# A change to a kernel

A Trainium2 kernel in raw Bass. Each change is traced through the code before it is run; then its result is given, and at the end why.

## The inputs

From the reference program:

~~~python
D_MODEL = 1024
BATCH = 1
SEQ = 128
DEPTH = 2
DEC_BATCH = 1
DEC_SEQ = 512
PAST_LEN = 128
GRID_W = 64
HEAD_DIM = 64
ATT_HEADS = 8
ATT_KV = 2
ATT_GROUP = ATT_HEADS // ATT_KV
WIN_HEADS = 8
WIN_KV = 2
WIN_GROUP = WIN_HEADS // WIN_KV
WINDOW = 128
Q_BLOCK = 128
ML_HEADS = 4
ML_DK = 64
ML_DV = 128
ML_CHUNK = 128
BRANCH_W = 512
N_BRANCH = 3
ROPE_THETA = 10000.0
AXIS_DIM = HEAD_DIM // 2
LN_EPS = 1e-6
RMS_EPS = 1e-6
F32 = jnp.float32
SPLIT_SIZES = (
    ATT_HEADS * HEAD_DIM, ATT_KV * HEAD_DIM, ATT_KV * HEAD_DIM, BRANCH_W,
    ML_HEADS * ML_DK, ML_HEADS * ML_DK, ML_HEADS * ML_DV, ML_HEADS * ML_DV,
    4 * ML_HEADS, BRANCH_W,
    WIN_HEADS * HEAD_DIM, WIN_KV * HEAD_DIM, WIN_KV * HEAD_DIM, BRANCH_W,
    N_BRANCH * D_MODEL,
)
N_IN = sum(SPLIT_SIZES)
kernel_name = 'hybrid_diffusion_prefix_trunk'
_drawn_inputs = setup_inputs
def setup_inputs(seed: int = 0) -> dict:
    key = jax.random.key(seed)
    ks = jax.random.split(key, 21)
    D = D_MODEL
    beta = (8.0 * DEPTH) ** -0.25
    def nrm(k, shape, scale=1.0):
        return jax.random.normal(k, shape, F32) * scale
    gate_bias_base = jnp.array([0.0, 3.0, 0.0, 3.0], F32)[None, :, None]
    return {
        'x_prompt': nrm(ks[0], (BATCH, SEQ, D)),
        'x_sample': nrm(ks[1], (DEC_BATCH, DEC_SEQ, D)),
        'cache_attn_k': nrm(ks[2], (DEC_BATCH, DEPTH, ATT_KV, PAST_LEN, HEAD_DIM)),
        'cache_attn_v': nrm(ks[3], (DEC_BATCH, DEPTH, ATT_KV, PAST_LEN, HEAD_DIM)),
        'cache_win_k': nrm(ks[4], (DEC_BATCH, DEPTH, WIN_KV, PAST_LEN, HEAD_DIM)),
        'cache_win_v': nrm(ks[5], (DEC_BATCH, DEPTH, WIN_KV, PAST_LEN, HEAD_DIM)),
        'state_mlstm_C': nrm(ks[6], (DEC_BATCH, DEPTH, 2, ML_HEADS, ML_DV, ML_DK), 0.1),
        'state_mlstm_n': nrm(ks[7], (DEC_BATCH, DEPTH, 2, ML_HEADS, ML_DK), 0.3),
        'state_mlstm_m': nrm(ks[8], (DEC_BATCH, DEPTH, 2, ML_HEADS)),
        'c': nrm(ks[9], (DEC_BATCH, D)),
        'c_ctx': nrm(ks[10], (D,)),
        'w_mod': nrm(ks[11], (DEPTH, D, 3 * D), 0.5 * D ** -0.5),
        'b_mod': nrm(ks[12], (DEPTH, 3 * D), 0.02),
        'w_in': nrm(ks[13], (DEPTH, D, N_IN), D ** -0.5),
        'qk_gain': 1.0 + nrm(ks[14], (DEPTH, 2, HEAD_DIM), 0.02),
        'sink_logit': nrm(ks[15], (DEPTH, WIN_KV, WIN_GROUP), 0.5),
        'mlstm_gate_bias': gate_bias_base + nrm(ks[16], (DEPTH, 4, ML_HEADS), 0.1),
        'w_branch': nrm(ks[17], (DEPTH, N_BRANCH, BRANCH_W, D), BRANCH_W ** -0.5),
        'w_out': nrm(ks[18], (DEPTH, D, D), beta * D ** -0.5),
        'ln_gain': 1.0 + nrm(ks[19], (DEPTH, D), 0.02),
        'ln_bias': nrm(ks[20], (DEPTH, D), 0.02),
    }
def setup_inputs(seed=0):
    import zlib
    import numpy as np
    out = dict(_drawn_inputs(seed))
    spreads = {}
    factors = {'cache_attn_k': 8.0,
     'cache_attn_v': 8.0,
     'cache_win_k': 8.0,
     'cache_win_v': 8.0,
     'state_mlstm_C': 8.0,
     'state_mlstm_n': 7.556,
     'state_mlstm_m': 7.739,
     'qk_gain': 2.736,
     'sink_logit': 64.0}
    for name, (base, spread) in spreads.items():
        noise = np.random.default_rng([zlib.crc32(name.encode()), seed]).standard_normal(out[name].shape)
        drawn = base * np.exp(spread * noise) if base else spread * noise
        out[name] = jnp.asarray(drawn.astype(out[name].dtype))
    for name, factor in factors.items():
        out[name] = (out[name] * factor).astype(out[name].dtype)
    return out
~~~

## The kernel

This version passes the check below. Parts that the changes do not touch are left out, as marked.

~~~python
from contextlib import ExitStack
import concourse.bass as bass
from concourse import mybir
F32 = mybir.dt.float32
F32R = mybir.dt.float32r
BF16 = mybir.dt.bfloat16
ALU = mybir.AluOpType
ACT = mybir.ActivationFunctionType
AX = mybir.AxisListType
P = 128
DEPTH = 2
D = 1024
KD = D // P
LT = 4
T = LT + 1
TOK = T * P
HD = 64
NH = 8
KV = 2
MH = 4
DV = 128
BW = 512
HALF = 512
# ... lines 24 to 29 left out
COL_C = COL_B_GATES + 4 * MH + BW
COL_G = COL_C + NH * HD + 2 * KV * HD + BW
BRANCH = {"A": 0, "B": 1, "C": 2}
# ... lines 33 to 40 left out
    for what, at in (("GB", (0, 1, 2, 4, 6, 8, 10, 12, 14, 16)), ("W", (3, 5, 7, 9)), ("CX", (12, 14)),
                     ("CS", (11, 13, 15, 16, 17, 18))):
# ... lines 43 to 63 left out
class Pieces:
    def __init__(self):
        self.items = []
        self.first = {}
        self.at = {}
        self.chunk = {}
        self.last = {}
        self.inner = []
        self.loaded = []
        self.splits = []
        self.order = {}
        self.by_act = {}
        self.slot = {}
        self.before = {}
        self.holder = {}
        self.turn = 0
    def add(self, layer, key, matrix, blocks, *columns, slots=None, of=None, by_act=False, last=T - 1,
            part=None):
        self.first.setdefault((layer, key), len(self.items))
        self.chunk[key] = blocks // 2
        part = range(blocks // 2) if part is None else part
        for i in part:
            k = 2 * i
            p = len(self.items)
            self.at.setdefault((layer, key), []).append(p)
            same = [q for q in range(p) if (self.items[q][0] == "mod") == (matrix == "mod")]
            self.inner.append(sum(q not in self.last for q in same) if matrix != "mod" else len(same))
            self.loaded.append(16 * len(columns) + (self.loaded[p - 3] if p >= 3 else 0))
            if matrix != "mod":
                self.order[p] = len(self.splits)
                self.splits.append(p)
                name = slots[i] if slots else None
                if name is None:
                    name = ("w0", "w1")[self.turn % 2]
                    self.turn += 1
                self.slot[p] = name
                self.before[p] = self.holder.get(name)
                self.holder[name] = p
            if by_act:
                self.by_act[p] = len(self.by_act)
            self.items.append((matrix, layer if of is None else of, k, columns))
        if matrix != "mod" and part[-1] == blocks // 2 - 1:
            self.last[len(self.items) - 1] = (layer, (*key, last))
class PsumPlan:
# ... lines 108 to 110 left out
        self.use = {}
        self.rolling = 0
        self.layer = 0
    def take(self, key, *banks):
        key = (self.layer, key)
        before = sorted({self.last[b] for b in banks if self.last[b]})
        lead = banks[0]
        self.count[lead] += 1
        for b in banks:
            self.last[b] = (lead, self.count[lead])
        self.use[key] = (lead, self.count[lead], before)
    def roll(self, key):
        self.take(key, self.rolling % 8)
        self.rolling += 1
    def roll_pair(self, key):
# ... lines 126 to 133 stand in the diff
Z_SLOTS = ("T1", "T2", "w0", "w1")
Z_STEPS = [(c, i) for two in ((0, 1), (2, 3)) for part in ((0, 1), (2, 3)) for c in two for i in part]
# ... lines 136 to 147 left out
def plan_program():
    pieces, psum = Pieces(), PsumPlan()
    for l in range(DEPTH):
        psum.layer = l
# ... lines 152 to 165 stand in the diff
    kv_columns = [(base + NH * HD, 2 * KV * HD) for base in (COL_A, COL_C)]
    if l == 0:
        add(("kv",), "in", KD, *kv_columns)
        add(("A", "q"), "in", KD, (COL_A, HALF))
# ... lines 170 to 192 left out
        psum.rolling = 1
    for br in MERGE_ORDER:
        if br != "B":
            base = COL_A if br == "A" else COL_C
            for name, col in (("q", 0), ("z", NH * HD + 2 * KV * HD)):
# ... lines 198 to 200 left out
                add((br, name), "in", KD, (base + col, HALF), slots=Z_SLOTS if z else None,
                    by_act=z and br == "A", last=3 if z else T - 1)
# ... lines 203 to 208 stand in the diff
                for n, (c, i) in enumerate(Z_STEPS):
                    if i == 0:
                        b = Z_BANKS[c] ^ other if Z_BANKS[c] < 4 else Z_BANKS[c]
                        psum.take((br, "z", c), b, b + 1)
                    if n in turns:
# ... lines 214 to 226 stand in the diff
                if s == 1:
                    psum.take((br, "qT", LT), *((6, 7) if br == "A" else (4, 5)))
                if s == NL:
                    psum.take((br, "Sctx"), *((0, 1) if br == "A" else (6, 7)))
                p = s - PT_AFTER
                if 0 <= p < NL:
# ... lines 233 to 244 stand in the diff
                    psum.roll(("B", "gates", 1))
                elif name == "T":
                    for t in range(T):
                        psum.roll(("B", "qkT", t))
                    psum.roll(("B", "C0T"))
# ... lines 250 to 264 left out
            for c in range(T):
                if c + 1 < T:
                    psum.take(("B", "ST", c + 1), *((0, 1) if c == 0 else (4, 5) if c % 2 == 0 else (6, 7)))
                for d in range(2):
                    b = 4 if (c, d) == (0, 0) else 2 * d
                    psum.take(("B", "ND", c, d), b, b + 1)
# ... lines 271 to 289 stand in the diff
    for t in range(T):
        if t < 3:
            psum.roll_pair(("mT", t))
    for hf in range(2):
        add(("out", hf), "out", KD, (hf * HALF, HALF), slots=OUT_SLOTS[hf])
    for n, (hf, tiles) in enumerate(out_calls(l)):
# ... lines 296 to 304 left out
def trunk_kernel(nc, x_prompt, x_sample, cache_attn_k, cache_attn_v, cache_win_k, cache_win_v,
# ... lines 306 to 309 left out
    pieces, psum = plan_program()
    NP = len(pieces.items)
    ctx = ExitStack()
    with ctx:
        ctx.enter_context(nc.allow_non_contiguous_dma(reason="states and columns of a few elements"))
        place = [0]
        base = nc.sbuf_base + (-nc.sbuf_base) % 64
        def at(name, shape, dt, offset):
            return nc.alloc_sbuf_tensor_at(name, shape, dt, offset=base + offset)
# ... lines 319 to 334 left out
        raw = fixed("raw", [P, 3, 2, HALF], F32)
        gate_at = place[0]
        gate_bc = fixed("gate_bc", [P, 2, D], F32)
# ... lines 338 to 391 left out
        arena = place[0]
# ... lines 393 to 409 left out
        pT = at("pT", [P, 2, T, 4, P], F32, arena + 23040)
        ks = at("ks", [P, T + 1, KV, 2, 2, HD], F32, arena + 79360)
        prc = at("prc", [P, NH, P], F32, arena + 79360)
        pTc = at("pTc", [P, NH, P], F32, arena + 83456)
        rtmp = at("rtmp", [P, 640], F32, arena + 41472)
# ... lines 415 to 420 stand in the diff
        zo = at("zo", [P, T, HALF], F32, arena + 10336)
        hs = at("hs", [P, T, HALF], F32, arena + 20576)
        kw = at("kw", [P, 8, MH * HD], F32, arena + 20576)
        kTm = at("kTm", [P, 2, TOK], F32, arena + 30816)
        qTm = at("qTm", [P, 2, TOK], F32, arena + 35936)
# ... lines 426 to 438 left out
        raw_in = [sem(f"raw_in{i}") for i in range(3)]
        raw_used = sem("raw_used")
        mod_used = sem("mod_used")
# ... lines 442 to 444 left out
        mod_in = [sem(f"mod_in{i}") for i in range(16)]
# ... lines 446 to 497 left out
        stored = each("stored")
# ... lines 499 to 504 left out
        def use(key, layer=None):
            return psum.use[here[0] if layer is None else layer, key]
        def wait_full(eng, key, layer=None):
            lead, n, _ = use(key, layer)
            eng.wait_ge(bank_full[lead], n)
        def wait_done(eng, key, layer=None):
            lead, n, _ = use(key, layer)
            eng.wait_ge(bank_done[lead], n)
        def bank_of(key):
            return use(key)[0]
        def full(key):
            return bank_full[bank_of(key)], 1
        def done(key):
            return bank_done[bank_of(key)], 1
        def bank(key, second=0):
            return pb[:, bank_of(key) + second, :]
# ... lines 521 to 526 left out
        def wait_piece(eng, p):
# ... lines 528 to 536 left out
            matrix = pieces.items[p][0]
# ... lines 538 to 546 left out
            elif name == "T" and p >= pieces.first[l, ("C", "z")]:
                wait_done(eng, ("A", "BR", 1, T - 1), l)
            elif name == "T" and l == 0:
                wait_full(eng, ("mod", 3), 0)
# ... lines 551 to 559 left out
        def _(sp):
            for t in range(2):
                sp.dma_start(xh[:, t, :], x_sample[0, tile_cols(t), :]).then_inc(x_in[t], 16)
            sp.dma_start(crow[0:KD, 0, :], c.rearrange("a (k p) -> (a k) p", p=P)).then_inc(c_in, 16)
            sp.dma_start(crow[KD:2 * KD, 0, :], c_ctx.rearrange("(k p) -> k p", p=P)).then_inc(c_in, 16)
            sp.dma_start(ident[:, :], consts[:, 0:P]).then_inc(c_in, 16)
            sp.wait_ge(init_pool, 4)
            for ll in range(DEPTH):
                sp.dma_start(bmod[32 * ll:32 * ll + 24, :], b_mod[ll].rearrange("(j p) -> j p", p=P)).then_inc(bmod_in, 16)
            for l in range(DEPTH):
                here[0] = l
                def of_layer(ap, pattern, ll=None, **k):
                    ll = l if ll is None else ll
                    return ap[ll:ll + 1].rearrange(pattern, **k)
                def load_stage(n, parts=range(2)):
                    for i in range(4):
                        for part in parts:
                            src = w_mod[0, 2 * i * P:(2 * i + 2) * P, part * D + n * 256:part * D + (n + 1) * 256]
                            sp.dma_start(stage[4 * n + i][:, :, part * 256:(part + 1) * 256],
# ... lines 579 to 594 stand in the diff
                        else:
                            src = w_branch[ll, matrix[1], rows, col:col + width]
# ... lines 597 to 602 stand in the diff
                    else:
                        wait_done(sp, ("kv", LT))
                    for which, out in ((0, k_out), (1, v_out)):
                        sp.dma_start(of_layer(out[0], "a v s d -> s (a v) d"),
                                     (kvt, kv2)[i][:, LT, which, :].rearrange("s (v d) -> s v d", v=KV))\
                            .then_inc(stored[l], 16)
                def load_small(ll):
                    for i, (k, v) in enumerate(((cache_attn_k, cache_attn_v), (cache_win_k, cache_win_v))):
                        for j, a in enumerate((k, v)):
                            sp.dma_start(cached[:, i, j, :].rearrange("s (v d) -> s v d", v=KV),
                                         of_layer(a[0], "a v s d -> s (a v) d", ll)).then_inc(small_in[ll], 16)
                    sp.dma_start(C0[:, :, :, :].rearrange("v a h d -> v (a h) d"),
                                 of_layer(state_C[0], "l a h v d -> v (l a h) d", ll)).then_inc(small_in[ll], 16)
                    for d in range(2):
                        sp.dma_start(n0[:, d, :], state_n[0, ll:ll + 1, d].rearrange(
                            "l (j e) d -> (l e d) j", e=2)).then_inc(small_in[ll], 16)
                        sp.dma_start(mcol[ROW0[d]:ROW0[d] + MH, 3 * d:3 * d + 1],
                                     state_m[0, ll:ll + 1, d].rearrange("l h -> h l")).then_inc(small_in[ll], 16)
                        for g in range(2):
                            r = 64 * g + ROW0[d]
                            sp.dma_start(gbias[r:r + MH, 0:1],
                                         gate_bias[ll:ll + 1, 2 * d + g].rearrange("l h -> h l"))\
                                .then_inc(small_in[ll], 16)
                    sp.dma_start(gains[:, :, :].rearrange("p a d -> p (a d)"),
                                 of_layer(qk_gain, "l a d -> l (a d)", ll).to_broadcast([P, 2 * HD])).then_inc(small_in[ll], 16)
                    sp.dma_start(sink[:, 0, :],
                                 of_layer(sink_logit, "l v g -> l (v g)", ll).to_broadcast([P, NH])).then_inc(small_in[ll], 16)
                    sp.dma_start(gwraw[:, :, :], w_in[ll:ll + 1, :, COL_B_GATES:COL_B_GATES + 4 * MH]
                                 .rearrange("l (k p) n -> p (l k) n", p=P)).then_inc(small_in[ll], 16)
# ... lines 632 to 641 left out
                for p in range(pieces.first[l, ("kv",)] + (3 if l == 0 else 0),
# ... lines 643 to 647 left out
                    if p == pieces.first[l, ("B", "G", 0)] + 3:
                        for d in range(2):
                            wait_done(sp, ("B", "CX", d))
                            sp.dma_start(of_layer(new_C[0], "l a h v d -> l a v h d")[0, d],
                                         co[:, d, 0:256].rearrange("v (h d) -> v h d", h=MH)).then_inc(stored[l], 16)
                            sp.dma_start(new_n[0, l:l + 1, d].rearrange("l h d -> l (h d)"),
                                         co[0:1, d, 256:512]).then_inc(stored[l], 16)
                            sp.dma_start(new_m[0, l:l + 1, d].rearrange("l h -> h l"),
                                         mcol[ROW0[d]:ROW0[d] + MH, 5:6]).then_inc(stored[l], 16)
                    if p == pieces.first[l, ("out", 0)]:
# ... lines 658 to 662 left out
                            src = (x_prompt, y_prompt)[l][0, :, :] if t == LT else (x_sample, y_sample)[l][0, tile_cols(t), :]
                            sp.dma_start(xh[:, t, :], src).then_inc(late_in[l], 16)
# ... lines 665 to 670 stand in the diff
            for t in range(T):
                sp.wait_ge(x1_ready[DEPTH - 1], t + 1)
# ... lines 673 to 677 left out
            sp.dma_start(y_prompt[0, :, HALF:D], xh[:, LT, HALF:D]).then_inc(out_stored, 16)
            for l in range(DEPTH):
                sp.wait_ge(stored[l], 16 * 10)
            sp.wait_ge(out_stored, 16 * (T + 1))
        @block.gpsimd
        def _(pool):
# ... lines 684 to 692 left out
            def split(p):
                nonlocal copies
                width = sum(w for _, w in pieces.items[p][3])
# ... lines 696 to 699 left out
                else:
                    copies += 1
                    pool.tensor_copy(hi, raw[:, p % 3, :, 0:width]).then_inc(raw_hi, 1)
# ... lines 703 to 706 left out
            def chunk(l, *key):
                first = pieces.first[l, key]
# ... lines 709 to 776 left out
        def _(pe):
# ... lines 778 to 785 left out
            for l in range(DEPTH):
                here[0] = l
                def acquire(key):
                    for lead, n in use(key)[2]:
                        pe.wait_ge(bank_done[lead], n)
                def modulation(b, k, src, last=False):
                    for q in range(4):
                        mm = pe.matmul(pb[32 * q:32 * q + 32, b, 0:P], csil[:, k, :], src[:, tile_cols(q)],
                                       start=(k == 0), stop=last)
                    return mm
                def modulation_bias(b, ll, blocks, last=True):
                    for q, block in enumerate(blocks):
                        r = 32 * ll + block
                        mm = pe.matmul(pb[32 * q:32 * q + 32, b, 0:P], ident[0:56, r:r + 1].to_broadcast([56, 32]),
                                       bmod[0:56, :], start=False, stop=last)
                    return mm
# ... lines 802 to 816 left out
                def turn_chunk(key, n):
                    acquire(key)
                    pe.transpose(pb[:, bank_of(key), P:2 * P], mrow[:, n % 2, :], ident[:, :]).then_inc(*full(key))
                def product(chunk, lhs, keys, width=HALF, tiles=range(T), part=None, by_tile=False, tile_ready=None,
                            block_ready=None, after=None):
                    at, count = pieces.at[here[0], chunk], pieces.chunk[chunk]
                    part = range(count) if part is None else part
# ... lines 824 to 851 left out
                def y_lhs(a, k, t):
                    return yT[:, a, k, tile_cols(t)]
                def project(chunk, lhs=act_lhs, **how):
                    product(chunk, lhs, {t: (*chunk, t) for t in range(T)}, **how)
# ... lines 856 to 866 left out
                def turn_start(n):
# ... lines 868 to 874 left out
                    mm.then_inc(*full(key))
# ... lines 876 to 886 left out
                if l == 0:
# ... lines 888 to 901 left out
                    for n in range(4):
                        project(("kv",), part=(n,), block_ready=lambda k: pe.wait_ge(u_ready[0], k + 1),
                                after=next_quarter)
                    project(("A", "q"))
                def gates():
# ... lines 907 to 942 stand in the diff
                            transpose_blocks((br, "kT", t), lambda i: ks[:, t, i // 2, i % 2, :, :]
# ... lines 944 to 948 left out
                    def gate_path():
                        first, turns = pieces.first[l, (br, "z")], z_turns(l, br)
                        for n, (c, i) in enumerate(Z_STEPS):
                            p, key = first + i, (br, "z", c)
                            if p not in split_seen:
                                pe.wait_ge(raw_used, pieces.order[p] + 1)
# ... lines 955 to 965 left out
                            if i == 3:
                                mm.then_inc(*full(key))
# ... lines 968 to 1047 left out
                    def values(v):
                        g, part = v // 4, v % 4
# ... lines 1050 to 1080 left out
                        if part == 2:
                            mm.then_inc(*(full(key) if hh else (pv_group[l], 1)))
                    for s in range(STEPS[br]):
# ... lines 1084 to 1086 left out
                            turned("qT", LT)
                        if s == NL:
# ... lines 1089 to 1096 stand in the diff
                        if (i, t) == (0, T - 1):
# ... lines 1098 to 1105 stand in the diff
                def mlstm():
                    w = DV + 1
                    project(("B", "qk"))
                    pe.wait_ge(gw_ready[l], 1)
                    for i, cs in enumerate((slice(0, TOK // 2), slice(TOK // 2, TOK))):
# ... lines 1111 to 1116 left out
                        mm.then_inc(*full(("B", "gates", i)))
# ... lines 1118 to 1120 left out
                        transpose_blocks(("B", "qkT", t), lambda i: tokqk[:, t, i // 2, tile_cols(i % 2)], 4)
# ... lines 1122 to 1124 left out
                    def columns():
# ... lines 1126 to 1128 left out
                        for t in range(T):
# ... lines 1130 to 1133 left out
                            if t == LT - 1:
                                mm.then_inc(*full(("B", "cols")))
# ... lines 1136 to 1213 left out
                    def outputs(c, d):
# ... lines 1215 to 1239 left out
                        mm.then_inc(*full(key))
# ... lines 1241 to 1250 left out
                            transpose_blocks(("B", "yT", c), lambda n: hs[:, ORDER[c], tile_cols(n)], 4)
                def merged_turned(t):
                    pe.wait_ge(merged_ready[l], t + 1)
                    transpose_blocks(("mT", t), lambda i: merged[:, t, tile_cols(i)], KD)
                def turn_merged(i, t):
                    if i == BW // P // 2 - 1 and t >= 3:
# ... lines 1257 to 1271 stand in the diff
                        merged_turned(3)
                        merged_turned(4)
                def turn_next(t):
                    pe.wait_ge(xn_ready[here[0]], t + 1)
                    transpose_blocks(("xT", t), lambda i: xn[:, tile_cols(i)], KD)
# ... lines 1277 to 1284 left out
                for n, (hf, tiles) in enumerate(calls):
                    project(("out", hf), tiles=tiles, tile_ready=(lambda t: wait_done(pe, ("mT", t))) if hf == 0 else None,
                            after=others_turned if n == 0 else first_turned if n == len(calls) - 1 else None)
                if l + 1 == DEPTH:
                    first = pieces.first[l, ("out", 1)]
                    for part in range(2):
# ... lines 1291 to 1298 left out
                        mm.then_inc(*full(key))
# ... lines 1300 to 1305 left out
                        project(("A", "q"), tiles=(t,), by_tile=True)
        @block.scalar
        def _(act):
# ... lines 1309 to 1321 left out
            for l in range(DEPTH):
# ... lines 1323 to 1369 left out
                def attention(br):
# ... lines 1371 to 1479 left out
                    def evacuate_PT(s):
# ... lines 1481 to 1491 left out
                        if br == "A":
# ... lines 1493 to 1498 left out
                            act.copy(dst[:, 0:LT, :], src).then_inc(*done(key))
                        else:
                            wait_full(act, key)
                            i0 = SLOT[blocks[0]] - (t >= 2)
                            act.copy(dst[:, i0:i0 + len(blocks), :], src[:, 0:len(blocks), :]).then_inc(*done(key))
                    for s in range(STEPS[br]):
# ... lines 1505 to 1519 left out
                        if 0 < v <= NL and v % (2 * LT) == 0:
                            j = v // (2 * LT) - 1
                            wait_done(act, (br, "O", j))
                            act.copy(yT[:, 0, j, 0:HALF], ytmp[:, :]).then_inc(y_hi[l], 1)
                    evacuate_context()
# ... lines 1525 to 1537 stand in the diff
                        act.copy(tokqk[:, t, 0, :], src[:, 0:256])
                        act.mul(tokqk[:, t, 1, :], src[:, 256:512], SCALE).then_inc(*done(("B", "qk", t)))
# ... lines 1540 to 1547 left out
                    for t in range(T):
# ... lines 1549 to 1551 left out
                        act.copy(kTm[:, :, tile_cols(t)], src[:, 1]).then_inc(*done(("B", "qkT", t)))
                    act.wait_ge(rows_dve[l], 2)
                    act.copy(RX[0:GR, :], rg[0:GR, :]).then_inc(rx_hi[l], 1)
# ... lines 1555 to 1558 left out
                    act.copy(R1X[0:GR, :], r1[0:GR, 0:HALF]).then_inc(rx_hi[l], 1)
# ... lines 1560 to 1600 left out
                        act.copy(yT[:, 0, :, tile_cols(ORDER[c])], bank(("B", "yT", c)).rearrange("p (j q) -> p j q", j=4))\
# ... lines 1602 to 1681 left out
        def _(dve):
# ... lines 1683 to 1699 left out
            for l in range(DEPTH):
# ... lines 1701 to 1710 left out
                def take_row(key, n):
                    wait_full(dve, key)
                    dve.tensor_copy(mrow[:, n % 2, :], pb[:, bank_of(key), 0:P]).then_inc(*done(key))
                def take_columns(key, c):
                    wait_full(dve, key)
                    src = pb[:, bank_of(key), P:2 * P].rearrange("p (q r) -> p q r", r=32)[:, :, 0:2]
                    dst = modc[:, 4 * c:4 * c + 4, :]
                    if c < 2:
                        ins = dve.tensor_copy(dst, src)
                    else:
                        ins = dve.tensor_scalar(dst, src, 1.0, None, ALU.add)
                    ins.then_inc(*done(key))
# ... lines 1723 to 1871 left out
                def attention(br):
# ... lines 1873 to 1892 left out
                    else:
# ... lines 1894 to 1896 left out
                        k_path(br)
                        k_lo(br)
# ... lines 1899 to 1905 stand in the diff
                        q_lo(br, 1)
# ... lines 1907 to 1926 left out
                    def normalise_context():
                        wait_done(dve, (br, "Sctx"))
# ... lines 1929 to 1983 left out
                    def gate_out(j):
# ... lines 1985 to 1988 left out
                        dve.scalar_tensor_tensor(out=ytmp[:, :], in0=bank(key), scalar=0.5, in1=zT[:, j, 0:HALF],
                                                 op0=ALU.mult, op1=ALU.mult).then_inc(*done(key))
                    def y_lo(j):
                        dve.wait_ge(y_hi[l], bi * T + j + 1)
# ... lines 1993 to 2019 stand in the diff
                            maximum_context()
                        if s == NL + PV_AFTER[br] + 1:
                            normalise_context()
                        if 2 < v <= NL + 2 and (v - 2) % (2 * LT) == 0:
# ... lines 2024 to 2029 stand in the diff
                    for d in range(2):
# ... lines 2031 to 2034 left out
                    for d in range(2):
                        for g in range(2):
                            o = 64 * g + ROW0[d]
                            ins = dve.tensor_tensor(gw[:, 1, :, o:o + MH],
# ... lines 2039 to 2045 stand in the diff
                    dve.memset(rb[0:GR, :], 0.0)
                    step(dve.memset(rg[0:GR, :], 0.0))
                    for i, cs in enumerate((slice(0, TOK // 2), slice(TOK // 2, TOK))):
                        wait_full(dve, ("B", "gates", i))
                        b, n = bank_of(("B", "gates", i)), cs.stop - cs.start
                        dve.tensor_scalar(rw[0:GR, cs], pb[0:GR, b, 0:n], gbias[0:GR, 0:1], None, ALU.add)
                        dve.tensor_scalar(rf[0:GR, cs], pb[64:64 + GR, b, 0:n], gbias[64:64 + GR, 0:1], None,
                                          ALU.add).then_inc(*done(("B", "gates", i)))
                    wait_done(dve, ("B", "gates", 1))
# ... lines 2055 to 2096 left out
                    dve.tensor_copy(CT[:, :, 0, :, 0:DV], bank(("B", "C0T")).rearrange("p (a j v) -> p a j v", a=2, j=2))\
# ... lines 2098 to 2149 left out
                        dve.scalar_tensor_tensor(out=z, in0=z, scalar=1.0, in1=bank(("B", "z", t)),
                                                 op0=ALU.add, op1=ALU.mult).then_inc(*done(("B", "z", t)))
# ... lines 2152 to 2211 left out
                    dve.wait_ge(stored[l], 16 * (4 + 6))
# ... lines 2213 to 2215 left out
                        dve.tensor_tensor(yT[:, 1, :, cs], bank(("B", "yT", c)).rearrange("p (j q) -> p j q", j=4),
                                          yT[:, 0, :, cs].bitcast(F32), ALU.subtract).then_inc(*done(("B", "yT", c)))
# ... lines 2218 to 2222 left out
                for bi, br in enumerate(MERGE_ORDER):
                    if br == "B":
                        mlstm()
                    else:
# ... lines 2227 to 2232 stand in the diff
                            if last:
                                merged_lo(0)
                            wait_full(dve, key)
                            wait_done(dve, (br, "G", hf, t))
# ... lines 2237 to 2242 left out
                            if bi:
                                wait_done(dve, key)
                                ins = dve.tensor_tensor(merged[:, t, cs], merged[:, t, cs], mt[:, t % 2, :], ALU.add)
                                if br == MERGE_ORDER[-1] and hf == 1:
# ... lines 2247 to 2252 stand in the diff
                for i in range(4):
                    wait_done(dve, ("gate", i))
# ... lines 2255 to 2410 left out
def shape_constants():
# ... lines 2412 to 2421 left out
    row, col = i[:, None], i[None, :]
# ... lines 2423 to 2452 left out
~~~

## The check

Each version is built for the chip and then run in the instruction-level simulator with its race detector on. The run must end, and the outputs must be finite and agree with the reference within bounds. A version can fail by a data race, a semaphore race, a deadlock, NaN or inf, wrong values, a read of memory that it has not written, or a refusal by the build. The simulator fills memory that was never written with NaN and refuses most reads of bytes that still belong to an earlier tile. The race detector takes semaphore waits and drains, with what follows from them, as order. Queue order serves between TensorE's matmuls and transposes, except in the row-tile case below; on another engine it does not order a compute instruction's write after an earlier compute instruction's read, whatever the distance. It also counts as data races, when nothing orders them, two engines on one PSUM bank and 32-partition quadrant, reads included; two matmuls from different row tiles of one tiling mode into one bank and quadrant; and two Pool instructions in which different Q7 cores both read or both write the same 16 partitions, the cores being counted from each operand's start partition. A wait on an engine's compute instruction covers its earlier compute instructions. Most reads of SBUF or PSUM bytes last written under another tensor's name are refused, padding included.

## Change 1, to the kernel above

~~~diff
--- before.py
+++ after.py
@@ -126,8 +126,16 @@
         self.rolling += self.rolling % 8 == 7
         self.take(key, self.rolling % 8, self.rolling % 8 + 1)
         self.rolling += 2
-LATE_CHUNKS = (((1, 0), (1, 2), (1, 1), (1, 3), (0, 4), (0, 5)), ((1, 4), (1, 5)))
-MOD_AT = ((*range(2, 8), *range(10, 28)), (2, 4, 6, 8, 10, 12, 14, 16))
+LATE_CHUNKS = [(1, 0), (1, 2), (1, 1), (1, 3), (0, 4), (0, 5), (1, 4), (1, 5)]
+MOD_SLOTS = 8
+LATE_LOADS = {(0, "A"): {2: range(0, 8), 8: range(8, 12), 12: range(12, 16)},
+              (0, "C"): {2: range(16, 24)}, (1, "A"): {2: range(24, 32)}}
+LATE_SUMS = {(0, "A", "BR", 0, 0, 4): ("sum", 0), (0, "A", "BR", 0, 1, 2): ("turn", 0),
+             (0, "A", "G", 1, 0, 4): ("sum", 1), (0, "A", "G", 1, 1, 4): ("turn", 1),
+             (0, "A", "G", 1, 2, 4): ("sum", 2), (0, "A", "BR", 1, 0, 4): ("turn", 2),
+             (0, "C", "q", 0, 1, 4): ("sum", 3), (0, "C", "q", 0, 2, 4): ("turn", 3),
+             (0, "C", "BR", 0, 0, 4): ("sum", 4), (0, "C", "BR", 1, 0, 4): ("sum", 5),
+             (1, "A", "BR", 0, 0, 4): ("sum", 6), (1, "A", "BR", 1, 0, 4): ("sum", 7)}
 OUT_SLOTS = (("A1", "A2", "M1", "M2"), ("Y1", "Y2", "w0", "w1"))
 KV_SLOTS = ("T1", "T2", "A1", "A2")
 Q_SLOTS = ("M1", "M2", "w0", "w1")
@@ -152,14 +160,13 @@
         plan_layer(l, pieces, psum)
     return pieces, psum
 O_BANKS = ((5, 5, 5, 5), (5, 6, 5, 2))
-def late_modulation(l, psum, s):
-    if s in MOD_AT[l][::4]:
-        n = MOD_AT[l].index(s) // 4
-        psum.take(("gmod", n), 6 + n % 2)
-    if s - 2 in MOD_AT[l][3::4]:
-        n = MOD_AT[l].index(s - 2) // 4
-        if LATE_CHUNKS[l][n][1] < 4:
-            psum.take(("gmodT", n), 6 + n % 2)
+def late_banks(psum, *place):
+    if place in LATE_SUMS:
+        what, n = LATE_SUMS[place]
+        if what == "sum":
+            psum.roll(("gmod", n))
+        else:
+            psum.roll(("gmodT", n))
 def plan_layer(l, pieces, psum):
     def add(*a, **k):
         pieces.add(l, *a, **k)
@@ -203,6 +210,8 @@
                 if not z:
                     for t in range(T):
                         psum.roll((br, name, t))
+                    for n, t in ((n, t) for n in range(4) for t in range(T)):
+                        late_banks(psum, l, br, name, 0, n, t)
                     continue
                 turns = z_turns(l, br)
                 other = 2 if (l, br) == (0, "C") else 0
@@ -214,13 +223,6 @@
                         what, t, b = turns[n]
                         b = b ^ other if b < 4 else b
                         psum.take((br, what, t), *((b,) if what == "kT" else (b, b + 1)))
-            if br == "C":
-                for n, (ll, c) in enumerate(LATE_CHUNKS[l]):
-                    if n == 1:
-                        add((br, "G", 0), "in", KD, (COL_G + BRANCH[br] * D, HALF), part=(0,))
-                    add(("gmod", ll, c), "mod", KD, (c * HALF, HALF), of=ll)
-                    if n == 1:
-                        add((br, "G", 0), "in", KD, (COL_G + BRANCH[br] * D, HALF), part=(1,))
             for s in range(STEPS[br]):
                 if s < NL:
                     psum.take((br, "S", s), *((2 * (s % 2), 2 * (s % 2) + 1) if br == "A" else (s % 3,)))
@@ -233,12 +235,12 @@
                     psum.take((br, "PT", p), (4 if br == "A" else 3) + p % 2)
                     if br == "A" and p % 4 == 0:
                         psum.take((br, "P5", p // 4), 6)
-                if br == "C":
-                    late_modulation(l, psum, s)
                 v = s - PV_AFTER[br]
                 if 0 <= v < NL and v % (2 * LT) == 0:
                     psum.take((br, "O", v // (2 * LT)), 7 if br == "A" else O_BANKS[l][v // (2 * LT)])
         else:
+            for i in range(4):
+                psum.roll(("gate", i))
             for name, col in (("qk", 0), ("gates", None), ("v", 512), ("T", None), ("o", 1024)):
                 if name == "gates":
                     psum.roll(("B", "gates", 0))
@@ -271,19 +273,17 @@
             psum.rolling = 4
         for hf in range(2):
             i = BRANCH[br]
-            add((br, "G", hf), "in", KD, (COL_G + i * D + hf * HALF, HALF),
-                part=(2, 3) if (br, hf) == ("C", 0) else None)
+            add((br, "G", hf), "in", KD, (COL_G + i * D + hf * HALF, HALF))
             add((br, "BR", hf), ("branch", i), BW // P, (hf * HALF, HALF))
             for name in ("G", "BR"):
                 for t in range(T):
                     psum.roll((br, name, hf, t))
+                for n, t in ((n, t) for n in range(4) for t in range(T)):
+                    late_banks(psum, l, br, name, hf, n, t)
                 if br != "B" and (name, hf) == ("G", 0):
                     keys = [(br, "PTctx", 0), (br, "PTctx", 1), (br, "Octx")]
                     for key in keys:
                         psum.roll(key)
-                    if br == "C":
-                        for i in range(4):
-                            psum.take(("gate", i), psum.use[l, keys[i % 3]][0])
                 if (br, name, hf) == ("B", "G", 0):
                     for c in range(T):
                         psum.take(("B", "yT", c), 1 + c % 3)
@@ -415,6 +415,7 @@
         ytmp = at("ytmp", [P, HALF], F32, arena + 44544)
         qT = at("qT", [P, NH, TOK], F32R, arena + 46592)
         kT = at("kT", [P, KV, 2, TOK + P], F32R, arena + 67072)
+        mod_raw = at("mod_raw", [P, MOD_SLOTS, 2, HALF], F32, arena + 46592)
         tg = at("tg", [P, T, HALF], F32, arena + 23040)
         mt = at("mt", [P, 2, HALF], F32, arena + 33280)
         v1 = at("v1", [P, T, MH, DV + 1], F32, arena)
@@ -579,16 +580,12 @@
                                          src.rearrange("(k p) n -> p k n", p=P)).then_inc(mod_in[4 * n + i], 16)
                 def load_piece(p):
                     matrix, ll, k, columns = pieces.items[p]
-                    if p - 3 in pieces.order:
+                    if p >= 3:
                         sp.wait_ge(raw_used, pieces.order[p - 3] + 1)
-                    elif p >= 3:
-                        sp.wait_ge(mod_used, pieces.inner[p - 3] + 1)
                     rows = slice(k * P, (k + 2) * P)
                     at_col = 0
                     for col, width in columns:
-                        if matrix == "mod":
-                            src = w_mod[ll, rows, col:col + width]
-                        elif matrix == "in":
+                        if matrix == "in":
                             src = w_in[ll, rows, col:col + width]
                         elif matrix == "out":
                             src = w_out[ll, rows, col:col + width]
@@ -597,6 +594,14 @@
                         sp.dma_start(raw[:, p % 3, :, at_col:at_col + width],
                                      src.rearrange("(k p) n -> p k n", p=P)).then_inc(raw_in[p % 3], 16)
                         at_col += width
+                def load_late(m):
+                    ll, c = LATE_CHUNKS[m // 4]
+                    if m >= MOD_SLOTS:
+                        sp.wait_ge(mod_used, m - MOD_SLOTS + 1)
+                    k = 2 * (m % 4)
+                    sp.dma_start(mod_raw[:, m % MOD_SLOTS, :, :],
+                                 w_mod[ll, k * P:(k + 2) * P, c * HALF:(c + 1) * HALF].rearrange("(k p) n -> p k n", p=P))\
+                        .then_inc(mod_in[m % MOD_SLOTS], 16)
                 def store_kv(i, k_out, v_out):
                     if i == 0:
                         sp.wait_ge(k_done[l], 1)
@@ -665,6 +670,12 @@
                         for i, a in enumerate((ln_gain, ln_bias)):
                             sp.dma_start(lnrow[:, i, :], a[l:l + 1, :].to_broadcast([P, D])).then_inc(late_in[l], 16)
                     load_piece(p)
+                    for br in ("A", "C"):
+                        n = p - pieces.first[l, (br, "G", 0)]
+                        for m in LATE_LOADS.get((l, br), {}).get(n, ()):
+                            if n == 2:
+                                wait_full(sp, (br, "Sctx"))
+                            load_late(m)
                 if l + 1 < DEPTH:
                     sp.wait_ge(stored[l], 16 * 10)
                     load_small(l + 1)
@@ -907,36 +918,35 @@
                     for i in range(4):
                         acquire(("gate", i))
                         which, hf = i // 2, i % 2
-                        wait_done(pe, ("gmod", len(LATE_CHUNKS[l]) - 2 + hf))
+                        wait_done(pe, ("gmod", 4 + hf if l == 0 else 6 + hf))
                         for q in range(4):
                             r = 32 * q + which
                             mm = pe.matmul(pb[:, bank_of(("gate", i)), tile_cols(q)], ident[:, r:r + 1].to_broadcast([P, P]),
                                            mrow[:, hf, :], start=True, stop=True)
                         mm.then_inc(*full(("gate", i)))
-                def late_step(s):
-                    chunks = LATE_CHUNKS[l]
-                    if s in MOD_AT[l]:
-                        n, i = divmod(MOD_AT[l].index(s), 4)
-                        ll, c = chunks[n]
-                        key = ("gmod", n)
-                        if i == 0:
-                            acquire(key)
-                        p = pieces.first[l, ("gmod", ll, c)] + i
-                        pe.wait_ge(raw_in[p % 3], pieces.loaded[p])
-                        for j in range(2):
-                            mm = modulation(bank_of(key), 2 * i + j, raw[:, p % 3, j, :])
+                def late_sum(n):
+                    key, (ll, c) = ("gmod", n), LATE_CHUNKS[n]
+                    acquire(key)
+                    b = bank_of(key)
+                    for m in range(4 * n, 4 * n + 4):
+                        pe.wait_ge(mod_in[m % MOD_SLOTS], 32 + 16 * (m // MOD_SLOTS + 1))
+                        for k in range(2):
+                            mm = modulation(b, 2 * (m % 4) + k, mod_raw[:, m % MOD_SLOTS, k, :])
                         mm.then_inc(mod_used, 1)
-                        if i == 3:
-                            modulation_bias(bank_of(key), ll, range(4 * c, 4 * c + 4)).then_inc(*full(key))
-                    if s - 2 in MOD_AT[l][3::4]:
-                        n = MOD_AT[l].index(s - 2) // 4
-                        if chunks[n][1] < 4:
-                            turn_chunk(("gmodT", n), (4 if l == 0 else 0) + n)
+                    modulation_bias(b, ll, range(4 * c, 4 * c + 4)).then_inc(*full(key))
+                def late(*place):
+                    if place in LATE_SUMS:
+                        what, n = LATE_SUMS[place]
+                        if what == "sum":
+                            late_sum(n)
+                        else:
+                            wait_done(pe, ("gmod", n))
+                            turn_chunk(("gmodT", n), n)
                 def attention(br):
                     bi = 0 if br == "A" else 1
                     kv_of = kvt if br == "A" else kv2
                     if br == "C":
-                        project((br, "q"))
+                        project((br, "q"), after=lambda i, t: late(l, br, "q", 0, i, t))
                     def turned(what, t):
                         if what == "kT":
                             pe.wait_ge(k_ready[l], bi * (T + 1) + t + 1)
@@ -1089,8 +1099,6 @@
                             scores_context()
                         if 0 <= s - PT_AFTER < NL:
                             probs_T(s - PT_AFTER)
-                        if br == "C":
-                            late_step(s)
                         if 0 <= s - PV_AFTER[br] < NL:
                             values(s - PV_AFTER[br])
                     def context(i, t):
@@ -1098,8 +1106,6 @@
                             probs_context()
                         if (i, t) == (1, T - 1):
                             values_context()
-                        if br == "C" and (i, t) == (2, T - 1):
-                            gates()
                     return context
                 def half(b):
                     return slice(b * HD, (b + 1) * HD)
@@ -1257,15 +1263,24 @@
                         merged_turned(t - 3)
                 for bi, br in enumerate(MERGE_ORDER):
                     if br == "B":
+                        gates()
                         mlstm()
                         between = mlstm_outputs
                     else:
                         between = attention(br)
                     for hf in range(2):
-                        project((br, "G", hf), after=None if hf else between)
+                        def beside_gate(i, t):
+                            if hf == 0:
+                                between(i, t)
+                            late(l, br, "G", hf, i, t)
+                        def beside_branch(i, t):
+                            if (br, hf) == ("B", 1):
+                                turn_merged(i, t)
+                            late(l, br, "BR", hf, i, t)
+                        project((br, "G", hf), after=beside_gate)
                         if hf == 0:
                             wait_y(pe, bi, br)
-                        project((br, "BR", hf), y_lhs, after=turn_merged if (br, hf) == ("B", 1) else None)
+                        project((br, "BR", hf), y_lhs, after=beside_branch)
                 merged_turned(2)
                 def others_turned(i, t):
                     if (i, t) == (0, OUT_FIRST[-1]):
@@ -1525,13 +1540,12 @@
                     wait_done(act, (br, "Octx"))
                     act.copy(yT[:, 0, :, HALF:TOK], ytmp[:, :].rearrange("p (j q) -> p j q", j=4))\
                         .then_inc(y_hi[l], 1)
-                    if br == "C":
-                        act.wait_ge(stored[l], 64)
-                        for i in range(4):
-                            wait_full(act, ("gate", i))
-                            act.copy(gate_bc[:, i // 2, (i % 2) * HALF:(i % 2 + 1) * HALF], bank(("gate", i)))\
-                                .then_inc(*done(("gate", i)))
                 def mlstm():
+                    act.wait_ge(stored[l], 64)
+                    for i in range(4):
+                        wait_full(act, ("gate", i))
+                        act.copy(gate_bc[:, i // 2, (i % 2) * HALF:(i % 2 + 1) * HALF], bank(("gate", i)))\
+                            .then_inc(*done(("gate", i)))
                     for t in range(T):
                         wait_full(act, ("B", "qk", t))
                         src = bank(("B", "qk", t))
@@ -1899,7 +1913,11 @@
                         if br == "A":
                             for t in range(T):
                                 q_squares(t)
+                        elif l == 0:
+                            late_row(3)
                         q_path(br, 0)
+                        if (l, br) == (0, "C"):
+                            late_columns(3)
                         q_path(br, 1)
                         q_lo(br, 0)
                         q_path(br, 2)
@@ -1993,27 +2011,12 @@
                         cs = slice(0, HALF)
                         dve.tensor_tensor(yT[:, 1, j, cs], ytmp[:, :], yT[:, 0, j, cs].bitcast(F32), ALU.subtract)\
                             .then_inc(y_ready[l], 1)
-                    def late_step(s):
-                        chunks = LATE_CHUNKS[l]
-                        if s - 1 in MOD_AT[l][3::4]:
-                            n = MOD_AT[l].index(s - 1) // 4
-                            if n >= 2:
-                                wait_full(dve, ("gmodT", n - 2))
-                            elif l:
-                                wait_full(dve, ("gate", 3), l - 1)
-                            take_row(("gmod", n), n)
-                        if s - 3 in MOD_AT[l][3::4]:
-                            n = MOD_AT[l].index(s - 3) // 4
-                            if chunks[n][1] < 4:
-                                take_columns(("gmodT", n), chunks[n][1])
                     for s in range(STEPS[br]):
                         v = s - PV_AFTER[br]
                         if 0 <= v < NL and (v + 1) % (2 * LT) == 0:
                             gate_out((v + 1) // (2 * LT) - 1)
                         if s < NL:
                             maximum(s)
-                        if br == "C":
-                            late_step(s)
                         if 1 <= s < NL + 1:
                             normalise(s - 1)
                         if s == NL:
@@ -2024,6 +2027,14 @@
                             y_lo((v - 2) // (2 * LT) - 1)
                     gate_context()
                     y_lo_context()
+                def late_row(n):
+                    if 2 <= n < 6:
+                        wait_full(dve, ("gmodT", n - 2))
+                    elif n >= 6:
+                        wait_full(dve, ("gate", 3), 0)
+                    take_row(("gmod", n), n)
+                def late_columns(n):
+                    take_columns(("gmodT", n), LATE_CHUNKS[n][1])
                 def mlstm():
                     wait_full(dve, ("C", "BR", 1, T - 1))
                     step(dve.memset(gw[:, :, :, :].rearrange("p a k n -> p (a k n)").bitcast(F32), 0.0))
@@ -2039,7 +2050,6 @@
                                                     gwraw[:, :, (2 * d + g) * MH:(2 * d + g + 1) * MH],
                                                     gw[:, 0, :, o:o + MH].bitcast(F32), ALU.subtract)
                     ins.then_inc(gw_ready[l], 1)
-                    wait_full(dve, ("gate", 3))
                     dve.memset(v1[:, :, :, DV:DV + 1], 1.0)
                     dve.memset(RX[:, :].bitcast(F32), 0.0)
                     dve.memset(R1X[:, :].bitcast(F32), 0.0)
@@ -2227,6 +2237,13 @@
                         attention(br)
                     for hf in range(2):
                         cs = slice(hf * HALF, (hf + 1) * HALF)
+                        if (l, br) == (0, "A"):
+                            late_row(0 if hf == 0 else 1)
+                            if hf:
+                                late_columns(1)
+                                late_row(2)
+                        elif (l, br) in ((0, "C"), (1, "A")):
+                            late_row((4 if l == 0 else 6) + hf)
                         for t in range(T):
                             key = (br, "BR", hf, t)
                             last = (br, hf, t) == (MERGE_ORDER[-1], 1, T - 1)
@@ -2247,6 +2264,10 @@
                                     ins.then_inc(merged_ready[l], 1)
                                 else:
                                     step(ins)
+                            if (l, br, hf, t) == (0, "A", 0, T - 1):
+                                late_columns(0)
+                            elif (l, br, hf, t) == (0, "A", 1, 0):
+                                late_columns(2)
                 for t in (3, 4):
                     merged_lo(t)
                 dve.wait_ge(late_in[l], 16 * (T + 2))
~~~

### Trace

1. The hunks in order.
- Tables: `LATE_LOADS` and `LATE_SUMS` replace `MOD_AT`. `late_banks` rolls banks for `gmod` and `gmodT`.
- Planner: the "mod" pieces leave `Pieces`, C's G0 is added whole, and the `gate` banks roll at B's start.
- SBUF: new `mod_raw`, 8 slots, at arena+46592.
- SP: `load_piece` loses its mod arm. `load_late` uses `mod_in[m % 8]` and `mod_used`, after a wait on `Sctx`.
- PE: `late_sum` and `late` run as `after` hooks, and `gates()` moves to B's start.
- ACT: the `gate_bc` copies move to the head of `mlstm`.
- DVE: `late_row` and `late_columns` are placed around C's q and the branch loops, and `wait_full(dve, ("gate", 3))` goes from `mlstm`.

2. Extent of `mod_raw`. It takes 8*2*512*4 = 32768 bytes, 46592 to 79360. `qT` is 8*640*4 = 20480 (to 67072) and `kT` is 2*2*768*4 = 12288 (to 79360). It therefore covers exactly these two and stops where `ks` begins.

3. Does a load overwrite live `qT` or `kT`? At n = 2, SP does `wait_full(sp, (br, "Sctx"))`. On PE, `scores_context` comes after the last S step, and TensorE matmuls complete in program order, so every score read is over. Loads at n = 8 and 12 follow on the same SP queue. Closed for loads against score reads.

4. Does C write `qT`/`kT` over unread mod data? Pieces after A's G0 run G0 0-3, BR0 4-5, G1 6-9, BR1 10-11, C q 12-15. Loads m = 12..15 go to slots 4..7, from byte 62976, over the end of `qT` and all of `kT`. `late_sum(3)` reads them at q (1, 4). C's transposes into these buffers are issued after the q projection, and their evacuation waits on a later PE instruction. That covers `late_sum(3)`, which had waited for the DMA. Loads 16..23 are read in C's BR0 and BR1, before B, and 24..31 in layer 1 A's BR0 and BR1. `qT` and `kT` are written again before the next scores. Closed, apart from arena tensors in left-out lines.

5. Semaphore counts. Two startup DMAs add to each of the 16 `mod_in`, so 32 stand. m = 0 waits 32+16 = 48, m = 8 waits 64, m = 24 waits 32+16*4 = 80. One slot has one late load in flight, because load m waits `mod_used >= m - 7`: m = 8 waits 1, m = 23 waits 16, m = 31 waits 24. Each `mod_used` increment sits on the last matmul of its piece. The Trainium skill's "DMA: Bandwidth & Descriptors" says two DMAs in flight on one semaphore can fill each other's count; that does not arise here.

6. Can SP block for ever? m = 8..11 need 1..4, from `late_sum(0)` in BR0 at piece 4, already loaded. m = 12..15 need 5..8, from `late_sum(1)` at piece 6. `late_sum(2)` at piece 8 reads m = 8..11, issued right after that piece. `late_sum(3)` at piece 13 needs those issued after piece 12. The `Sctx` wait comes after G0's third load, and the scores need only z pieces. No cycle.

7. DVE against PE in layer 0 A. With G0 starting at roll r: ctx r+5..7, BR0 r+8..12, gmod0 r+13, gmodT0 r+14, G1 r+15..19, gmod1 r+20, gmodT1 r+21, gmod2 r+22, BR1 r+23..27, gmodT2 r+28. gmod1 reuses BR0 tile 4's bank, released by DVE at the end of hf 0, before `late_row(1)`. gmod2 reuses gmodT0's, released by `late_columns(0)`. gmodT2 reuses gmod1's. `late_row(0)` waits on a sum at (0, 4), before BR0 completes, and nothing it blocks is needed by that sum. `late_columns(2)` after tile 0 waits on a turn already issued. No cycle.

8. `mrow` reuse. Row n goes to slot n%2. `late_row(2)` to `late_row(5)` wait on gmodT0 to gmodT3. Rows 0 and 1 wait on `gmod` full, which covers the startup transposes. Rows 6 and 7 wait for layer 0's gate 3. Gates take 4+hf or 6+hf, which land in slot hf. No stale row.

9. `modc` is overwritten with layer 1's columns during layer 0 A and C. Layer 0's projections, issued earlier on PE, needed everything made from it, and the turn's full count covers them. The order (1,0), (1,2), (1,1), (1,3) passes through `LATE_CHUNKS[n][1]`, matching the modulation rows. The matmul operands keep dtype and shape.

10. Gates at B's start. `gates()` waits for gmod 4 and 5, released by DVE before each branch loop. gate0..3 reuse G1 tiles 3, 4 and BR1 tiles 0, 1, all released. ACT waits `stored[l] >= 64` before B's later stores can increment it, because those await `CX`, which needs ACT's later B work. The removed DVE wait stood before memsets of `v1`, `RX` and `R1X`. Gate matmuls read `mrow` and `ident`, and no printed line places them there.

11. Rolled banks shift under the fixed ones. Layer 0 A gains six rolls, so C's q starts at r+29 where it started at r+23. The z banks stay at `Z_BANKS[c] ^ other if Z_BANKS[c] < 4 else Z_BANKS[c]`. Could the first z step await a late q tile whose `q_path` awaits a turn inside the z steps? `acquire` takes true prior users, so there is no race, only a possible cycle. `q_path`'s waits, `Z_BANKS` and `z_turns` are left out, so this stays open. Within q, gmod3 and gmodT3 reuse BR1 tiles 3 and 4, and `late_row(3)` precedes `q_path(br, 0)`, so PE's turn is served.

12. Weighing. No printed line gives a certain fault. The riskiest new access is the DMA into `mod_raw` over `qT`/`kT`, closed by `wait_full(sp, (br, "Sctx"))` and by PE order before C's transposes. The residual risk is a deadlock from the shifted q banks or an unseen arena alias. The forecast is a pass.

Verdict before the run: it passes the check (chance of passing: 66 in 100).

### Result

The version passed the check. It also gave the right result on a Trainium2 chip.

## Why change 1 passed

A near version deadlocked:

~~~text
DeadlockException: Deadlock detected!
simulate(): machine quiescent with 9 timeline(s) still parked — deadlock:
  Core 0: DVE waits for PE, PE waits for ACT, ACT waits for DVE.
  Core 0: DVE is stuck at I-13541 (EventSemaphore, just before kernel.py:1994): bank_full5 (Sem105) is 22 and must be >= 24. PE I-3166 (Matmult, kernel.py:1054) would add 1, but comes 8 instructions after I-3158, where PE is stuck; 72 more instructions would add to it.
[cut]
~~~

From that version to this one:

~~~diff
--- before.py
+++ after.py
@@ -131,5 +131,5 @@
 LATE_LOADS = {(0, "A"): {2: range(0, 8), 8: range(8, 12), 12: range(12, 16)},
               (0, "C"): {2: range(16, 24)}, (1, "A"): {2: range(24, 32)}}
-LATE_SUMS = {(0, "A", "G", 0, 2, 4): ("sum", 0), (0, "A", "BR", 0, 0, 4): ("turn", 0),
+LATE_SUMS = {(0, "A", "BR", 0, 0, 4): ("sum", 0), (0, "A", "BR", 0, 1, 2): ("turn", 0),
              (0, "A", "G", 1, 0, 4): ("sum", 1), (0, "A", "G", 1, 1, 4): ("turn", 1),
              (0, "A", "G", 1, 2, 4): ("sum", 2), (0, "A", "BR", 1, 0, 4): ("turn", 2),
@@ -2265,6 +2265,8 @@
                                 else:
                                     step(ins)
-                            if (l, br, t) == (0, "A", 0):
-                                late_columns(2 if hf else 0)
+                            if (l, br, hf, t) == (0, "A", 0, T - 1):
+                                late_columns(0)
+                            elif (l, br, hf, t) == (0, "A", 1, 0):
+                                late_columns(2)
                 for t in (3, 4):
                     merged_lo(t)
~~~

The easiest break was the order of rolled banks beside A's first gate projection. After all G tiles, the planner rolls `late_banks(...)` and only then the context keys. On PE, `beside_gate` calls `between(i, t)`, so `values_context()` runs at `(1, T - 1)`, while all five G tiles are still accumulating.

In the near version `(0, "A", "G", 0, 2, 4): ("sum", 0)` rolled `gmod` 0 before the context keys. With G on r..r+4, `gmod` took r+5, the `PTctx` pair r+6 and r+7, and `Octx` r+8, which modulo 8 is G tile 0's bank. PE then needed that open bank released by ACT. ACT stood at `wait_done(act, (br, "Octx"))`, and DVE awaited `Octx`. The message prints a cycle through the same three engines, though its printed part gives only DVE's wait. `bank_full5` at 22 with 24 wanted fits G tile 0 as 23 and `Octx` as 24. The named pair's keys are likely, since those lines are left out.

Here `(0, "A", "BR", 0, 0, 4): ("sum", 0)` leaves the context keys on r+5..r+7, clear of G, and puts `gmod` 0 on r+13. The rule comes from the code: `acquire` waits for the planned prior users, so a key issued while a projection's tile is still accumulating must not be planned after that tile onto its bank. The moved `late_columns(0)` follows the turn to `(1, 2)`; no run separates its effect.

The trace in hindsight. Step 7 decided it: its roll list "ctx r+5..7" is right and keeps the context off G's r..r+4. It did not say that those keys are issued while G is open, which is the deadlock the near version shows; it tested only the new keys and their releases.

Step 10 is false for layer 1: "gate0..3 reuse G1 tiles 3, 4 and BR1 tiles 0, 1" holds in layer 0, where `gmod` 5 adds a roll. In layer 1 they reuse G1 tiles 2, 3, 4 and BR1 tile 0, also released.

Step 11 left the q banks open over left-out `q_path`, `Z_BANKS` and `z_turns`; the pass settles that no deadlock follows. Step 4's arena caveat is settled likewise. Step 5's 32 rests on left-out calls of `load_stage` and on left-out startup DMAs that ACT issues. Its sum for m = 24 is false: 32+16*4 is 96, not 80; the code computes the count itself, so the conclusion stands.

To carry over. When keys are added to a rolling PSUM plan, compare planner order with PE issue order around each hook inside an open projection, and count modulo 8 whether a key issued mid-projection lands on one of its accumulating banks.
